# A change to a kernel

A Trainium2 kernel in Tile for eight cores. Each change is traced through the code before it is run; then its result is given, and at the end why.

## The inputs

From the reference program:

~~~python
D_MODEL = 1024
BATCH = 1
SEQ = 256
DEPTH = 1
CHUNK = 64
WINDOW = 128
WINDOW_CHUNKS = WINDOW // CHUNK
HEAD_DIM = 64
N_Q_HEADS = D_MODEL // HEAD_DIM
N_KV_HEADS = 2
GQA_GROUP = N_Q_HEADS // N_KV_HEADS
ATTN_DIM = N_Q_HEADS * HEAD_DIM
KV_DIM = N_KV_HEADS * HEAD_DIM
POOL_WINDOWS = (2, 4, 8, 16)
N_POOL_GROUPS = len(POOL_WINDOWS)
POOL_DIM = D_MODEL // 2
POOL_GROUP_DIM = POOL_DIM // N_POOL_GROUPS
SPLITS = [ATTN_DIM, ATTN_DIM + KV_DIM, ATTN_DIM + 2 * KV_DIM,
          ATTN_DIM + 2 * KV_DIM + POOL_DIM, ATTN_DIM + 2 * KV_DIM + POOL_DIM + D_MODEL]
IN_DIM = ATTN_DIM + 2 * KV_DIM + POOL_DIM + 2 * D_MODEL
N_EXPERTS = 32
TOP_K = 4
D_FF = D_MODEL
SWIGLU_ALPHA = 1.702
SWIGLU_LIMIT = 7.0
MOE_BLOCK = 256
LN_EPS = 1e-5
DEEPNORM_ALPHA = (2 * DEPTH) ** 0.25
DEEPNORM_BETA = (8 * DEPTH) ** -0.25
NEG_INF = -1e30
kernel_name = "hybrid_swa_sink_pool_moe_deepnorm"
_drawn_inputs = setup_float32
def setup_float32(seed: int = 0) -> dict:
    key = jax.random.key(0)
    ks = jax.random.split(key, 20)
    L, D = DEPTH, D_MODEL
    nrm = lambda k, shape, s: jax.random.normal(k, shape, jnp.float32) * s
    return {
        "x": nrm(ks[0], (BATCH, SEQ, D), 1.0),
        "w_in": nrm(ks[1], (L, D, IN_DIM), D ** -0.5),
        "b_in": nrm(ks[2], (L, IN_DIM), 0.01),
        "sinks": nrm(ks[3], (L, N_Q_HEADS), 0.5),
        "w_o_attn": nrm(ks[4], (L, ATTN_DIM, D), ATTN_DIM ** -0.5),
        "w_pool_mix": nrm(ks[5], (L, N_POOL_GROUPS, POOL_GROUP_DIM, POOL_GROUP_DIM), POOL_GROUP_DIM ** -0.5),
        "pool_scale": 1.0 + nrm(ks[6], (L, POOL_DIM), 0.02),
        "w_o_pool": nrm(ks[7], (L, POOL_DIM, D), POOL_DIM ** -0.5),
        "w_out": nrm(ks[8], (L, D, D), DEEPNORM_BETA * D ** -0.5),
        "ln1_g": 1.0 + nrm(ks[9], (L, D), 0.02),
        "ln1_b": nrm(ks[10], (L, D), 0.02),
        "w_router": nrm(ks[11], (L, D, N_EXPERTS), D ** -0.5),
        "b_router": nrm(ks[12], (L, N_EXPERTS), 0.01),
        "w_gu": nrm(ks[13], (L, N_EXPERTS, D, 2 * D_FF), D ** -0.5),
        "b_gu": nrm(ks[14], (L, N_EXPERTS, 2 * D_FF), 0.01),
        "w_down": nrm(ks[15], (L, N_EXPERTS, D_FF, D), DEEPNORM_BETA * D_FF ** -0.5),
        "b_down": nrm(ks[16], (L, N_EXPERTS, D), 0.01),
        "ln2_g": 1.0 + nrm(ks[17], (L, D), 0.02),
        "ln2_b": nrm(ks[18], (L, D), 0.02),
    }
def setup_float32(seed=0):
    import zlib
    import numpy as np
    out = dict(_drawn_inputs(seed))
    spreads = {}
    factors = {'b_in': 8.0,
     'sinks': 8.0,
     'pool_scale': 4.711,
     'b_router': 3.417,
     'b_gu': 8.0,
     'b_down': 8.0,
     'ln2_g': 2.872,
     'ln2_b': 2.903}
    for name, (base, spread) in spreads.items():
        noise = np.random.default_rng([zlib.crc32(name.encode()), seed]).standard_normal(out[name].shape)
        drawn = base * np.exp(spread * noise) if base else spread * noise
        out[name] = __import__('jax').numpy.asarray(drawn.astype(out[name].dtype))
    for name, factor in factors.items():
        out[name] = (out[name] * factor).astype(out[name].dtype)
    return out
def setup_inputs():
    return {k: jnp.asarray(v).astype(jnp.bfloat16) for k, v in setup_float32(0).items()}
~~~

## The kernel

This version passes the check below. Parts that the changes do not touch are left out, as marked.

~~~python
import numpy as np
from concourse import mybir
import concourse.bass as bass
bf = mybir.dt.bfloat16
f32 = mybir.dt.float32
u32 = mybir.dt.uint32
Act = mybir.ActivationFunctionType
ALU = mybir.AluOpType
AX = mybir.AxisListType
ALPHA = 2.0 ** 0.25
EPS = 1e-5
CAP = 64
NEG = -1e30
def input_shard_spec():
    A = ("core_a", "core_b", "hbm")
    return {
        "w_gu": (None, A, None, None),
        "w_down": (None, A, None, None),
        "b_gu": (None, A, None),
        "b_down": (None, A, None),
        "w_o_attn": (None, None, A),
        "w_o_pool": (None, None, A),
        "w_out": (None, A, None),
    }
def pool_table():
    import ml_dtypes
    t = np.arange(128)[:, None]
    t2 = np.arange(128)[None, :]
    res = []
    for w in (2, 4, 8, 16):
        band = ((t <= t2) & (t > t2 - w)).astype(np.float64)
        eye = (t == t2).astype(np.float64)
        b00 = band / np.minimum(t2 + 1, w) - eye
        b01 = (t > t2 + 128 - w).astype(np.float64) / w
        b11 = band / w - eye
        full = np.concatenate([b00, b01, b11], 1).astype(np.float32)
        hi = full.astype(ml_dtypes.bfloat16)
        lo = (full - hi.astype(np.float32))[:, :16].astype(ml_dtypes.bfloat16)
        res.append(np.concatenate([hi, lo], 1))
    return np.stack(res, 0)
def kernel(tc, ins, outs):
    nc = tc.nc
    out = outs[0][0]
    sync_dep = mybir.DependencyInfo(mybir.DependencyClass.Sync, mybir.DependencyReason.DATA)
    pid = nc.partition_id()
# ... lines 46 to 52 stand in the diff
        x1_all = cp.tile([128, 8, 256], bf, name="x1_all")
        g_all = cp.tile([128, 2, 32], bf, name="g_all")
        m_in = cp.tile([128, 8, 256], bf, name="m_in")
        out_all = cp.tile([128, 8, 256], bf, name="out_all")
        shared = [r_all[:], o_all[:], h_in[:], x1_all[:], g_all[:], m_in[:], out_all[:]]
        stream = []
        DEPTH = 3
        def bulk(out_ap, in_ap):
            ins_ = nc.sync.dma_start(out=out_ap, in_=in_ap)
            if len(stream) >= DEPTH:
                tc.add_manual_dep(ins_.ins, stream[-DEPTH].ins.name, sync_dep, reason="throttle")
            stream.append(ins_)
            return ins_
        mp_cm = tc.sbuf_pool(name="mx", bufs=1)
        mp = mp_cm.__enter__()
        xs = mp.tile([128, 2, 1024], bf, name="xs")
        x_r = ins["x"][0].rearrange("(a p) f -> p a f", p=128)
        for a in range(2):
            bulk(xs[:, a, :], x_r[:, a, :])
        w_in = ins["w_in"][0].rearrange("(kt p) n -> p kt n", p=128)
        kvh = pid // 4
# ... lines 74 to 96 stand in the diff
        small(gt[:], g_tab[bass.ds(pid // 2, 1), :, :].rearrange("o p f -> (o p) f"))
# ... lines 98 to 103 stand in the diff
        small(psc4[:], ins["pool_scale"].rearrange("o (g p) -> (o g) p", p=128))
        wo_p = mp.tile([128, 4, 128], bf, name="wo_p")
        bulk(wo_p[:], ins["w_o_pool"][0].rearrange("(kt p) n -> p kt n", p=128))
        wo_a = mp.tile([128, 8, 128], bf, name="wo_a")
        bulk(wo_a[:], ins["w_o_attn"][0].rearrange("(p kt) n -> p kt n", p=128))
# ... lines 109 to 131 stand in the diff
        ones = cp.tile([128, 256], bf, name="ones")
# ... lines 133 to 150 stand in the diff
        nc.gpsimd.affine_select(out=idb[:], in_=ones[:, 0:128], pattern=[[-1, 128]], compare_op=ALU.is_equal,
                                fill=0.0, base=0, channel_multiplier=1)
        nc.gpsimd.affine_select(out=tri[:], in_=ones[:, 0:128], pattern=[[1, 128]], compare_op=ALU.is_ge,
                                fill=0.0, base=0, channel_multiplier=-1)
        nc.vector.tensor_copy(idf[:], idb[:])
        nc.gpsimd.affine_select(out=sel4[:], in_=ones[0:4, 0:128], pattern=[[1, 128]], compare_op=ALU.is_ge,
                                fill=0.0, base=0, channel_multiplier=-32)
        nc.gpsimd.affine_select(out=sel4[:], in_=sel4[:], pattern=[[-1, 128]], compare_op=ALU.is_ge,
                                fill=0.0, base=31, channel_multiplier=32)
        nc.gpsimd.affine_select(out=sele[:], in_=ones[0:4, 0:256].rearrange("p (e c) -> p e c", e=4),
                                pattern=[[1, 4], [0, 64]], compare_op=ALU.is_equal,
                                fill=0.0, base=0, channel_multiplier=-1)
# ... lines 163 to 174 stand in the diff
            for j in range(4):
# ... lines 176 to 196 stand in the diff
                inc = cc.remote_dma_broadcast_einops(dst, src, remote_sem=sem[i], **kw)
                cc.wait_inc(sem[i], inc, acquire=[dst_buf])
            xT = mp.tile([128, 8, 256], bf, name="xT")
            for g in range(2):
                pt = pp.tile([128, 4, 256], bf, name="ps")
                for i in range(4):
                    kt = g * 4 + i
                    for a in range(2):
# ... lines 205 to 228 stand in the diff
                    nc.tensor.matmul(pu[:, a, :], xT[:, kt, a * 128:(a + 1) * 128], W["u"][:, kt, :], start=(kt == 0), stop=False)
                nc.tensor.matmul(pu[:, a, :], ones[0:1, 0:128], brow["u"], start=False, stop=True)
            u_sb = mp.tile([128, 2, 64], bf, name="u_sb")
            nc.vector.tensor_copy(u_sb[:], pu[:])
            pr = pp.tile([64, 256], f32, name="ps")
            nc.tensor.matmul(pr[:, 0:128], u_sb[:, 0, :], gt[:, 0:128], start=True, stop=True)
            nc.tensor.matmul(pr[:, 0:16], u_sb[:, 0, :], gt[:, 384:400], start=False, stop=True, skip_group_check=True)
            nc.tensor.matmul(pr[:, 128:256], u_sb[:, 0, :], gt[:, 128:256], start=True, stop=False)
            nc.tensor.matmul(pr[:, 128:256], u_sb[:, 1, :], gt[:, 256:384], start=False, stop=True)
# ... lines 238 to 265 stand in the diff
                if n == 0:
                    nc.tensor.matmul(psS[:, 0, 0:64], ql, kT[:, 0:64], start=True, stop=True)
                else:
                    nc.tensor.matmul(psS[:, n, :], ql, kT[:, (n - 1) * 64:(n + 1) * 64], start=True, stop=True)
            mx = cp.tile([128, 4], f32, name="mx")
            nc.vector.tensor_reduce(out=mx[:, 0:1], in_=psS[:, 0, 0:64], axis=AX.X, op=ALU.max)
            nc.vector.tensor_reduce(out=mx[:, 1:4], in_=psS[:, 1:4, :], axis=AX.X, op=ALU.max)
            nm = cp.tile([128, 4], f32, name="nm")
            nc.vector.tensor_scalar(out=nm[:], in0=mx[:], scalar1=0.125, scalar2=snk[:, 0:1], op0=ALU.mult, op1=ALU.max)
            nc.vector.tensor_scalar(out=nm[:], in0=nm[:], scalar1=-1.0, scalar2=None, op0=ALU.mult)
            p_sb = mp.tile([128, 4, 128], bf, name="p_sb")
            den = cp.tile([128, 4], f32, name="den")
            esk = cp.tile([128, 4], f32, name="esk")
            for n in range(4):
                kk = 64 if n == 0 else 128
                nc.scalar.activation(out=p_sb[:, n, 0:kk], in_=psS[:, n, 0:kk], func=Act.Exp, bias=nm[:, n:n + 1],
                                     scale=0.125, accum_out=den[:, n:n + 1])
            nc.scalar.activation(out=esk[:], in_=nm[:], func=Act.Exp, bias=snk[:, 0:1], scale=1.0)
            nc.vector.tensor_tensor(out=den[:], in0=den[:], in1=esk[:], op=ALU.add)
            nc.vector.reciprocal(den[:], den[:])
            for n in range(4):
                kk = 64 if n == 0 else 128
                nc.vector.tensor_scalar(out=p_sb[:, n, 0:kk], in0=p_sb[:, n, 0:kk], scalar1=den[:, n:n + 1],
                                        scalar2=None, op0=ALU.mult)
            pT_ps = pp.tile([128, 4, 128], bf, name="ps")
            pT = mp.tile([128, 4, 128], bf, name="pT")
            nc.tensor.transpose(pT_ps[0:64, 0, :], p_sb[:, 0, 0:64], idb[:])
            for n in range(1, 4):
                nc.tensor.transpose(pT_ps[:, n, :], p_sb[:, n, :], idb[:])
            nc.scalar.copy(pT[0:64, 0, :], pT_ps[0:64, 0, :])
            nc.vector.tensor_copy(pT[:, 1:4, :], pT_ps[:, 1:4, :])
            po = pp.tile([128, 4, 2, 64], f32, name="ps")
            for n in range(4):
                kk = 64 if n == 0 else 128
                vi = max(n - 1, 0)
                nc.tensor.matmul(po[:, n, :, :].rearrange("p a b -> p (a b)"),
                                 v_sb[0:kk, vi, :, :].rearrange("p a b -> p (a b)"),
                                 pT[0:kk, n, :], start=True, stop=True)
            oT = mp.tile([128, 256], bf, name="oT")
            for h in range(2):
                sl = slice(h * 64, (h + 1) * 64)
                eng = nc.vector.tensor_copy if h == 0 else nc.scalar.copy
                eng(oT[sl, :].rearrange("p (n q) -> p n q", n=4), po[sl, :, h, :])
            exchange(1, o_all[:], oT[:], o_all[:], repeat="R (p k) f -> S (R p) k f", sizes=dict(p=16, k=8))
            pgt = pp.tile([128, 2, 256], f32, name="ps")
            proj_t(lambda kt: W["ga"][:, kt, :], brow["ga"], pgt[:, 0, :])
# ... lines 312 to 317 stand in the diff
                for h in range(2):
                    nc.tensor.matmul(pm[:], wmix[:, 2 * g + h, :], r_all[:, 2 * g + h, :], start=(h == 0), stop=(h == 1))
                nc.vector.tensor_scalar(out=ym[:, g, :], in0=pm[:], scalar1=psc[:, g:g + 1], scalar2=None, op0=ALU.mult)
            pyp = pp.tile([128, 256], f32, name="ps")
            for g in range(4):
                nc.tensor.matmul(pyp[:], wo_p[:, g, :], ym[:, g, :], start=(g == 0), stop=(g == 3))
            t2 = mp.tile([128, 256], f32, name="t2")
            nc.vector.scalar_tensor_tensor(out=t2[:], in0=th[:, 1, :], scalar=1.0, in1=pyp[:], op0=ALU.add, op1=ALU.mult)
            pya = pp.tile([128, 256], f32, name="ps")
            for kt in range(8):
                nc.tensor.matmul(pya[:], wo_a[:, kt, :], o_all[:, kt, :], start=(kt == 0), stop=(kt == 7))
            t1 = mp.tile([128, 256], f32, name="t1")
            nc.vector.scalar_tensor_tensor(out=t1[:], in0=th[:, 0, :], scalar=1.0, in1=pya[:], op0=ALU.add, op1=ALU.mult)
            mg = mp.tile([128, 256], bf, name="mg")
            nc.vector.tensor_tensor(out=mg[:], in0=t1[:], in1=t2[:], op=ALU.add)
            hp = mp.tile([128, 4, 2, 256], bf, name="hp")
            for a in range(2):
                for h in range(2):
                    ph = pp.tile([128, 2, 256], f32, name="ps")
                    nc.tensor.matmul(ph[:].rearrange("p a b -> p (a b)"), mg[:, a * 128:(a + 1) * 128],
                                     w_out[:, h * 512:(h + 1) * 512], start=True, stop=True)
                    if h == 0:
                        nc.vector.tensor_scalar(out=hp[:, 2 * h:2 * h + 2, a, :], in0=ph[:], scalar1=0.5, scalar2=None, op0=ALU.mult)
# ... lines 341 to 381 stand in the diff
            ptx = pp.tile([128, 2, 128], f32, name="ps")
            for j in range(2):
                nc.tensor.transpose(ptx[:, j, :], x1[:, j * 128:(j + 1) * 128], idf[:])
            x1T = cp.tile([128, 2, 128], f32, name="x1T")
            nc.scalar.copy(x1T[:], ptx[:])
            plg = pp.tile([32, 32], f32, name="ps")
            for q in range(4):
                for j in range(2):
                    nc.tensor.matmul(plg[:], x1T[:, j, q * 32:(q + 1) * 32], wr[:, 2 * q + j, :],
                                     start=(q == 0 and j == 0), stop=False)
            nc.tensor.matmul(plg[:], onef[:], br[:], start=False, stop=True)
            lg = cp.tile([32, 32], f32, name="lg")
            nc.vector.tensor_copy(lg[:], plg[:])
            v8 = cp.tile([32, 8], f32, name="v8")
            i8 = cp.tile([32, 8], u32, name="i8")
            nc.vector.max(out=v8[:], in_=lg[:])
            nc.vector.max_index(out=i8[:], in_max=v8[:], in_values=lg[:])
            nv0 = cp.tile([32, 1], f32, name="nv0")
            nc.vector.tensor_scalar(out=nv0[:], in0=v8[:, 0:1], scalar1=-1.0, scalar2=None, op0=ALU.mult)
            e4 = cp.tile([32, 4], f32, name="e4")
            se = cp.tile([32, 1], f32, name="se")
            nc.scalar.activation(out=e4[:], in_=v8[:, 0:4], func=Act.Exp, bias=nv0[:, 0:1], scale=1.0, accum_out=se[:, 0:1])
# ... lines 404 to 406 left out
            nc.vector.tensor_scalar(out=e4[:], in0=e4[:], scalar1=se[:, 0:1], scalar2=None, op0=ALU.mult)
            gk = ep.tile([32, 4, 32], f32, name="gk")
            for k in range(4):
                nc.vector.tensor_scalar(out=gk[:, k, :], in0=iota0[:], scalar1=i4[:, k:k + 1], scalar2=e4[:, k:k + 1],
                                        op0=ALU.is_equal, op1=ALU.mult)
            gown32 = cp.tile([32, 32], bf, name="gown32")
            g32f = cp.tile([32, 32], f32, name="g32f")
            nc.vector.tensor_reduce(out=g32f[:], in_=gk[:].rearrange("p k e -> p e k"), axis=AX.X, op=ALU.add)
            nc.vector.tensor_copy(gown32[:], g32f[:])
            exchange(4, g_all[:], gown32[:], g_all[:], repeat="R (a p) e -> S (R p) a e", sizes=dict(a=2, p=16))
            go = cp.tile([128, 2, 4], bf, name="go")
            pid_v = nc.vector.partition_id()
            nc.vector.tensor_copy(go[:], g_all[:, :, bass.ds(pid_v * 4, 4)])
            mk = cp.tile([128, 2, 4], bf, name="mk")
            nc.vector.tensor_scalar(out=mk[:], in0=go[:], scalar1=0.0, scalar2=None, op0=ALU.is_gt)
            ppos = pp.tile([128, 2, 4], f32, name="ps")
            nc.tensor.matmul(ppos[:, 0, :], tri[:], mk[:, 0, :], start=True, stop=True)
            nc.tensor.matmul(ppos[:, 1, :], ones[:, 0:128], mk[:, 0, :], start=True, stop=False)
            nc.tensor.matmul(ppos[:, 1, :], tri[:], mk[:, 1, :], start=False, stop=True)
            pmk = cp.tile([128, 2, 4], bf, name="pmk")
            nc.vector.tensor_tensor(out=pmk[:], in0=ppos[:], in1=mk[:], op=ALU.mult)
            P = ep.tile([128, 2, 4, CAP], bf, name="P")
            PG = ep.tile([128, 2, 4, CAP], bf, name="PG")
            nc.vector.tensor_tensor(out=P[:].rearrange("p a e c -> p (a e) c"),
                                    in0=iota1[:, None, :].broadcast_to([128, 8, CAP]),
                                    in1=pmk[:].rearrange("p a e -> p (a e)")[:, :, None].broadcast_to([128, 8, CAP]),
                                    op=ALU.is_equal)
            nc.vector.tensor_tensor(out=PG[:].rearrange("p a e c -> p (a e) c"),
                                    in0=P[:].rearrange("p a e c -> p (a e) c"),
                                    in1=go[:].rearrange("p a e -> p (a e)")[:, :, None].broadcast_to([128, 8, CAP]),
                                    op=ALU.mult)
            xg = ep.tile([128, 8, 4, CAP], bf, name="xg")
            for q in range(4):
                pg = pp.tile([128, 2, 256], f32, name="ps")
                for j in range(2):
                    for a in range(2):
                        nc.tensor.matmul(pg[:, j, :], x1_all[:, 2 * q + a, j * 128:(j + 1) * 128],
                                         P[:, a, :, :].rearrange("p e c -> p (e c)"), start=(a == 0), stop=(a == 1))
                eng = nc.vector.tensor_copy if q % 2 == 0 else nc.scalar.copy
                eng(xg[:, 2 * q:2 * q + 2, :, :].rearrange("p k e c -> p k (e c)"), pg[:])
            pgo = pp.tile([4, 2, 128], bf, name="ps")
            for a in range(2):
                nc.tensor.transpose(pgo[:, a, :], go[:, a, :], idb[:])
            goT = ep.tile([4, 2, 128], bf, name="goT")
            nc.vector.tensor_copy(goT[:], pgo[:])
            pst = pp.tile([128, 4, 2, 128], bf, name="ps")
            PGd = ep.tile([128, 2, 4, 2, CAP], bf, name="PGd")
            for a in range(2):
                nc.gpsimd.tensor_copy(PGd[:, a], PG[:, a, :, None, :].broadcast_to([128, 4, 2, CAP]))
            for e in range(4):
                for a in range(2):
                    nc.tensor.transpose(pst[:, e, a, :], PGd[:, a, e, :, :].rearrange("p h c -> p (h c)"), idb[:])
# ... lines 459 to 464 stand in the diff
                for g in range(2):
                    pb = pp.tile([128, 512], f32, name="ps")
                    for h in range(2):
                        c0 = g * 1024 + h * 512
                        nc.tensor.matmul(pb[h * 64:(h + 1) * 64, :], sele[:, e, :], bgu[:, c0:c0 + 512],
                                         start=True, stop=False, skip_group_check=True)
                    pgu[e].append(pb)
                for kt in range(8):
                    for g in range(2):
                        for h in range(2):
                            c0 = g * 1024 + h * 512
                            nc.tensor.matmul(pgu[e][g][h * 64:(h + 1) * 64, :], xg[:, kt, e, :],
                                             gu_t[e, kt][:, c0:c0 + 512],
                                             start=False, stop=(kt == 7), skip_group_check=True)
            def swiglu(e):
                gs = e2.tile([128, 512], f32, name="gs")
                nc.vector.tensor_scalar(out=gs[:], in0=pgu[e][0][:], scalar1=0.5, scalar2=3.5, op0=ALU.mult, op1=ALU.min)
                tg = e2.tile([128, 512], f32, name="tg")
                nc.scalar.activation(out=tg[:], in_=gs[:], func=Act.Tanh, scale=1.702)
                us = e2.tile([128, 512], f32, name="us")
                nc.vector.tensor_scalar(out=us[:], in0=pgu[e][1][:], scalar1=7.0, scalar2=-7.0, op0=ALU.min, op1=ALU.max)
                nc.vector.scalar_tensor_tensor(out=gs[:], in0=tg[:], scalar=1.0, in1=gs[:], op0=ALU.add, op1=ALU.mult)
                ac = e2.tile([128, 512], bf, name="ac")
                nc.vector.scalar_tensor_tensor(out=ac[:], in0=us[:], scalar=1.0, in1=gs[:], op0=ALU.add, op1=ALU.mult)
                pat = pp.tile([128, 4, 128], bf, name="ps")
                for j in range(4):
                    nc.tensor.transpose(pat[:, j, :], ac[:, j * 128:(j + 1) * 128], idb[:])
                aT = e2.tile([128, 4, 2, 64], bf, name="aT")
                nc.scalar.copy(aT[:].rearrange("p j h c -> p j (h c)"), pat[:])
                aTs[e] = aT
            def down(e):
                py = pp.tile([128, 512], f32, name="ps")
                for hh in range(2):
                    for j in range(4):
                        kt = hh * 4 + j
                        for h in range(2):
                            nc.tensor.matmul(py[h * 64:(h + 1) * 64, :], aTs[e][:, j, hh, :],
                                             dn_t[e, kt][:, h * 512:(h + 1) * 512], start=(kt == 0), stop=(kt == 7),
                                             skip_group_check=True)
                ys = ep.tile([128, 512], bf, name=f"ys{e}")
                nc.vector.tensor_copy(ys[:], py[:])
                yss[e] = ys
            def combine(e):
                for a in range(2):
                    for h in range(2):
                        sl = slice(h * 64, (h + 1) * 64)
                        nc.tensor.matmul(acc[a, h][:], ST[sl, e, a, :], yss[e][sl, :], start=False, stop=True,
                                         skip_group_check=True)
            gate_up(0)
            swiglu(0)
# ... lines 515 to 550 stand in the diff
~~~

## The check

Each version is built for the chip and then run in the instruction-level simulator with its race detector on. The run must end, and the outputs must be finite and agree with the reference within bounds. A version can fail by a data race, a semaphore race, a deadlock, NaN or inf, wrong values, a read of memory that it has not written, or a refusal by the build. The simulator fills memory that was never written with NaN and refuses most reads of bytes that still belong to an earlier tile. Tile gives a tile its slot at its first write; tiles of one tag take their slots in the order in which the code first writes them, while other ready work may be reordered; a deadlock over slots is found when the kernel is built.

## Change 1, to the kernel above

~~~diff
--- before.py
+++ after.py
@@ -46,7 +46,7 @@
     g_tab = nc.inline_tensor(pool_table(), name="pool_table")
     with tc.sbuf_pool(name="c", bufs=1) as cp, tc.sbuf_pool(name="wst", bufs=14) as wp, \
             tc.sbuf_pool(name="s", bufs=1) as sp, \
-            tc.psum_pool(name="ps", bufs=8) as pp:
+            tc.psum_pool(name="ps", bufs=4) as pp, tc.psum_pool(name="pa", bufs=4) as pa:
         r_all = cp.tile([64, 8, 256], bf, name="r_all")
         o_all = cp.tile([128, 8, 256], bf, name="o_all")
         h_in = cp.tile([128, 8, 256], bf, name="h_in")
@@ -74,23 +74,21 @@
         b_in = ins["b_in"]
         W = {}
         bvec = mp.tile([1, 576], bf, name="bvec")
+        sk = mp.tile([1, 2], bf, name="sk")
         def small(o, i):
             nc.sync.dma_start(out=o, in_=i)
         W["q"] = mp.tile([128, 8, 128], bf, name="w_q")
         bulk(W["q"][:], w_in[:, :, bass.ds(pid * 128, 128)])
+        small(bvec[0:1, 0:128], b_in[0:1, bass.ds(pid * 128, 128)])
+        small(bvec[0:1, 128:256].rearrange("o (a n) -> o a n", a=2),
+              b_in[0:1, 1024:1280].rearrange("o (a n) -> o a n", a=2)[:, :, bass.ds(kvh * 64, 64)])
+        small(sk[:], ins["sinks"][0:1, bass.ds(pid * 2, 2)])
         for i, nm in enumerate("kv"):
             W[nm] = mp.tile([128, 8, 64], bf, name="w_" + nm)
             bulk(W[nm][:], w_in[:, :, bass.ds(1024 + i * 128 + kvh * 64, 64)])
-        small(bvec[0:1, 0:128], b_in[0:1, bass.ds(pid * 128, 128)])
-        small(bvec[0:1, 128:256].rearrange("o (a n) -> o a n", a=2),
-              b_in[0:1, 1024:1280].rearrange("o (a n) -> o a n", a=2)[:, :, bass.ds(kvh * 64, 64)])
         small(bvec[0:1, 256:320], b_in[0:1, bass.ds(1280 + pid * 64, 64)])
-        small(bvec[0:1, 320:576].rearrange("o (a n) -> o a n", a=2),
-              b_in[0:1, 1792:3840].rearrange("o (a n) -> o a n", a=2)[:, :, bass.ds(pid * 128, 128)])
         brow = {"q": bvec[0:1, 0:128], "k": bvec[0:1, 128:192], "v": bvec[0:1, 192:256], "u": bvec[0:1, 256:320],
                 "ga": bvec[0:1, 320:448], "gp": bvec[0:1, 448:576]}
-        sk = mp.tile([1, 2], bf, name="sk")
-        small(sk[:], ins["sinks"][0:1, bass.ds(pid * 2, 2)])
         W["u"] = mp.tile([128, 8, 64], bf, name="w_u")
         bulk(W["u"][:], w_in[:, :, bass.ds(1280 + pid * 64, 64)])
         gt = mp.tile([128, 400], bf, name="gt")
@@ -98,6 +96,9 @@
         for i, nm in enumerate(("ga", "gp")):
             W[nm] = mp.tile([128, 8, 128], bf, name="w_" + nm)
             bulk(W[nm][:], w_in[:, :, bass.ds(1792 + 1024 * i + pid * 128, 128)])
+            if i == 0:
+                small(bvec[0:1, 320:576].rearrange("o (a n) -> o a n", a=2),
+                      b_in[0:1, 1792:3840].rearrange("o (a n) -> o a n", a=2)[:, :, bass.ds(pid * 128, 128)])
         wmix = mp.tile([64, 8, 128], bf, name="wmix")
         bulk(wmix[:], ins["w_pool_mix"][0].rearrange("g (h p) n -> p (g h) n", p=64))
         psc4 = mp.tile([4, 128], bf, name="psc4")
@@ -109,23 +110,21 @@
         w_out = mp.tile([128, 1024], bf, name="w_out")
         bulk(w_out[:], ins["w_out"][0])
         vec4 = mp.tile([4, 4, 256], bf, name="vec4")
+        wr_b = cp.tile([128, 8, 32], bf, name="wr_b")
+        br_b = cp.tile([1, 32], bf, name="br_b")
+        bgu = cp.tile([4, 2048], bf, name="bgu")
+        bdn = cp.tile([4, 1024], bf, name="bdn")
+        x_own = cp.tile([128, 256], bf, name="x_own")
+        x_o = ins["x"][0].rearrange("(a s p) (q f) -> q a p s f", a=2, p=16, q=4)
+        pend = []
         for i, nm in enumerate(("ln1_g", "ln1_b", "ln2_g", "ln2_b")):
-            small(vec4[:, i, :], ins[nm].rearrange("o (q f) -> (o q) f", q=4))
-        wr_b = cp.tile([128, 8, 32], bf, name="wr_b")
-        small(wr_b[:], ins["w_router"][0].rearrange("(kt p) n -> p kt n", p=128))
-        br_b = cp.tile([1, 32], bf, name="br_b")
-        small(br_b[:], ins["b_router"][0:1, :])
-        bgu = cp.tile([4, 2048], bf, name="bgu")
-        small(bgu[:], ins["b_gu"][0])
-        bdn = cp.tile([4, 1024], bf, name="bdn")
-        small(bdn[:], ins["b_down"][0])
-        x_own = cp.tile([128, 256], bf, name="x_own")
-        x_o = ins["x"][0].rearrange("(a s p) (q f) -> a q p s f", a=2, p=16, q=4)
-        def load_x_own():
-            for q in range(4):
-                for a in range(2):
-                    j = q * 2 + a
-                    small(x_own[j * 16:(j + 1) * 16, :], x_o[a, q][:, bass.ds(pid, 1), :].rearrange("p s f -> p (s f)"))
+            pend.append((vec4[:, i, :], ins[nm].rearrange("o (q f) -> (o q) f", q=4)))
+        for j in range(8):
+            pend.append((x_own[j * 16:(j + 1) * 16, :], x_o[j // 2, j % 2][:, bass.ds(pid, 1), :].rearrange("p s f -> p (s f)")))
+        pend.append((wr_b[:], ins["w_router"][0].rearrange("(kt p) n -> p kt n", p=128)))
+        pend.append((br_b[:], ins["b_router"][0:1, :]))
+        pend.append((bgu[:], ins["b_gu"][0]))
+        pend.append((bdn[:], ins["b_down"][0]))
         idb = cp.tile([128, 128], bf, name="idb")
         idf = cp.tile([128, 128], f32, name="idf")
         tri = cp.tile([128, 128], bf, name="tri")
@@ -133,18 +132,21 @@
         sel4 = cp.tile([4, 128], bf, name="sel4")
         sele = cp.tile([4, 4, 64], bf, name="sele")
         m32 = cp.tile([128, 4, 32], f32, name="m32")
+        m32n = cp.tile([128, 4, 32], f32, name="m32n")
+        sel = cp.tile([128, 2, 32], bf, name="sel")
         m32a = cp.tile([128, 32], f32, name="m32a")
         iota1 = cp.tile([128, CAP], bf, name="iota1")
         iota0 = cp.tile([32, 32], f32, name="iota0")
+        onef = cp.tile([1, 32], f32, name="onef")
         neghalf = cp.tile([128, 1], f32, name="neghalf")
-        onef = cp.tile([1, 32], f32, name="onef")
+        nc.gpsimd.memset(neghalf[:], -0.5)
         selk = cp.tile([1, 2, 128], bf, name="selk")
         nc.gpsimd.memset(ones[:], 1.0)
-        nc.gpsimd.memset(neghalf[:], -0.5)
         nc.gpsimd.memset(onef[:], 1.0)
-        epsv = cp.tile([128, 2], f32, name="epsv")
-        nc.vector.memset(epsv[:, 0:1], 0.0)
+        epsv = cp.tile([128, 3], f32, name="epsv")
+        nc.vector.memset(epsv[:], 0.0)
         nc.vector.memset(epsv[:, 1:2], EPS)
+        nc.vector.memset(sel[:], 0.0)
         nc.gpsimd.memset(selk[:], 0.0)
         nc.gpsimd.memset(selk[:, 0, 0:64], 1.0)
         nc.gpsimd.memset(selk[:, 1, 64:128], 1.0)
@@ -163,12 +165,13 @@
         nc.vector.tensor_reduce(out=m32a[:], in_=idf[:].rearrange("p (i m) -> p m i", i=4), axis=AX.X, op=ALU.add)
         nc.vector.tensor_scalar(out=m32[:], in0=m32a[:, None, :].broadcast_to([128, 4, 32]), scalar1=1.0 / 1024,
                                 scalar2=None, op0=ALU.mult)
+        nc.vector.tensor_scalar(out=m32n[:], in0=m32[:], scalar1=-1.0, scalar2=None, op0=ALU.mult)
+        for a in range(2):
+            with nc.allow_low_precision("0/1 values"):
+                nc.vector.tensor_reduce(out=sel[:, a, a * 16:(a + 1) * 16], in_=idf[:].rearrange("p (r m) -> p m r", r=8),
+                                        axis=AX.X, op=ALU.add)
         nc.gpsimd.iota(iota1[:], pattern=[[1, CAP]], base=1, channel_multiplier=0, allow_small_or_imprecise_dtypes=True)
         nc.gpsimd.iota(iota0[:], pattern=[[1, 32]], base=0, channel_multiplier=0, allow_small_or_imprecise_dtypes=True)
-        wr = cp.tile([128, 8, 32], f32, name="wr")
-        nc.vector.tensor_copy(wr[:], wr_b[:])
-        br = cp.tile([1, 32], f32, name="br")
-        nc.vector.tensor_copy(br[:], br_b[:])
         gu_t, dn_t = {}, {}
         def load_gu(e):
             src = ins["w_gu"][0, e].rearrange("(kt p) n -> p kt n", p=128)
@@ -176,21 +179,30 @@
                 t = wp.tile([128, 2, 2048], bf, name="wt")
                 for i in range(2):
                     bulk(t[:, i, :], src[:, 2 * j + i, :])
+                    for _ in range(3):
+                        if pend:
+                            small(*pend.pop(0))
                     gu_t[e, 2 * j + i] = t[:, i, :]
         def load_dn(e):
             src = ins["w_down"][0, e].rearrange("(kt p) n -> p kt n", p=128)
             for j in range(2):
-                t = wp.tile([128, 4, 1024], bf, name="wt")
-                for i in range(2):
-                    bulk(t[:, 2 * i:2 * i + 2, :], src[:, 4 * j + 2 * i:4 * j + 2 * i + 2, :])
-                for i in range(4):
-                    dn_t[e, 4 * j + i] = t[:, i, :]
+                if e < 3:
+                    t = wp.tile([128, 4, 1024], bf, name="wt")
+                    for i in range(2):
+                        bulk(t[:, 2 * i:2 * i + 2, :], src[:, 4 * j + 2 * i:4 * j + 2 * i + 2, :])
+                    for i in range(4):
+                        dn_t[e, 4 * j + i] = t[:, i, :]
+                else:
+                    t = wp.tile([128, 8, 512], bf, name="wt")
+                    for i in range(2):
+                        q = 2 * j + i
+                        bulk(t[:, :, i * 256:(i + 1) * 256], src[:, :, q * 256:(q + 1) * 256])
+                        dn_t[e, "q", q] = t[:, :, i * 256:(i + 1) * 256]
         load_gu(0)
-        load_x_own()
         load_dn(0)
         load_gu(1)
         load_dn(1)
-        cc_cm = tc.collective(replica_groups=[list(range(8))], shared_outs=shared, sems=7)
+        cc_cm = tc.collective(replica_groups=[list(range(8))], shared_outs=shared, sems=9)
         with cc_cm as cc:
             sem = list(cc.sems)
             def exchange(i, dst, src, dst_buf, **kw):
@@ -205,24 +217,37 @@
                         nc.tensor.transpose(pt[:, i, a * 128:(a + 1) * 128], xs[:, a, kt * 128:(kt + 1) * 128], idb[:])
                 nc.vector.tensor_copy(xT[:, g * 4:g * 4 + 2, :], pt[:, 0:2, :])
                 nc.scalar.copy(xT[:, g * 4 + 2:g * 4 + 4, :], pt[:, 2:4, :])
-            gb = cp.tile([128, 4, 256], f32, name="gb")
-            for i in range(2):
-                pg = pp.tile([128, 2, 256], f32, name="ps")
-                for k in range(2):
-                    nc.tensor.matmul(pg[:, k, :], sel4[:], vec4[:, 2 * i + k, :], start=True, stop=True)
-                nc.scalar.copy(gb[:, 2 * i:2 * i + 2, :], pg[:])
-            psc = cp.tile([128, 4], f32, name="psc")
             snk = cp.tile([128, 1], f32, name="snk")
-            pq = pp.tile([128, 8], f32, name="ps")
-            nc.tensor.matmul(pq[:, 0:4], psc4[:], idb[0:4, 0:4], start=True, stop=True)
+            pq = pa.tile([128, 8], f32, name="ps")
             for k in range(2):
                 nc.tensor.matmul(pq[:, 4:5], selk[:, k, :], sk[:, k:k + 1], start=(k == 0), stop=(k == 1))
-            nc.vector.tensor_copy(psc[:], pq[:, 0:4])
             nc.vector.tensor_copy(snk[:], pq[:, 4:5])
             def proj_t(w_ap, b_ap, ps_ap):
                 for kt in range(8):
                     nc.tensor.matmul(ps_ap, w_ap(kt), xT[:, kt, :], start=(kt == 0), stop=False)
                 nc.tensor.matmul(ps_ap, b_ap, ones[0:1, 0:256], start=False, stop=True)
+            qblk = mp.tile([128, 4, 2, 64], bf, name="qblk")
+            nc.gpsimd.memset(qblk[:], 0.0)
+            pqk = pp.tile([128, 2, 256], f32, name="ps")
+            proj_t(lambda kt: W["q"][:, kt, :], brow["q"], pqk[:, 0, :])
+            for h in range(2):
+                sl = slice(h * 64, (h + 1) * 64)
+                for kt in range(8):
+                    nc.tensor.matmul(pqk[sl, 1, :], W["k"][:, kt, :], xT[:, kt, :], start=(kt == 0), stop=False)
+                nc.tensor.matmul(pqk[sl, 1, :], brow["k"], ones[0:1, 0:256], start=False, stop=True)
+            kT = mp.tile([128, 256], bf, name="kT")
+            for h in range(2):
+                sl = slice(h * 64, (h + 1) * 64)
+                nc.vector.tensor_copy(qblk[sl, :, h, :], pqk[sl, 0, :].rearrange("p (n q) -> p n q", n=4))
+            nc.scalar.copy(kT[:], pqk[:, 1, :])
+            v_sb = mp.tile([128, 3, 2, 64], bf, name="v_sb")
+            pv = pp.tile([128, 3, 64], f32, name="ps")
+            for i in range(3):
+                for kt in range(8):
+                    nc.tensor.matmul(pv[:, i, :], xT[:, kt, i * 64:i * 64 + 128], W["v"][:, kt, :], start=(kt == 0), stop=False)
+                nc.tensor.matmul(pv[:, i, :], ones[0:1, 0:128], brow["v"], start=False, stop=True)
+            for h in range(2):
+                nc.vector.tensor_copy(v_sb[:, :, h, :], pv[:])
             pu = pp.tile([128, 2, 64], f32, name="ps")
             for a in range(2):
                 for kt in range(8):
@@ -238,28 +263,6 @@
             r_sb = mp.tile([64, 256], bf, name="r_sb")
             nc.vector.tensor_copy(r_sb[:], pr[:])
             exchange(0, r_all[:], r_sb[:], r_all[:], repeat="R p f -> S p R f")
-            qblk = mp.tile([128, 4, 2, 64], bf, name="qblk")
-            nc.gpsimd.memset(qblk[:], 0.0)
-            pqk = pp.tile([128, 2, 256], f32, name="ps")
-            proj_t(lambda kt: W["q"][:, kt, :], brow["q"], pqk[:, 0, :])
-            wk2 = mp.tile([128, 8, 2, 64], bf, name="wk2")
-            bk2 = mp.tile([1, 2, 64], bf, name="bk2")
-            nc.gpsimd.tensor_copy(wk2[:], W["k"][:, :, None, :].broadcast_to([128, 8, 2, 64]))
-            nc.gpsimd.tensor_copy(bk2[:], brow["k"][:, None, :].broadcast_to([1, 2, 64]))
-            proj_t(lambda kt: wk2[:, kt, :, :].rearrange("p a b -> p (a b)"), bk2[:].rearrange("p a b -> p (a b)"), pqk[:, 1, :])
-            kT = mp.tile([128, 256], bf, name="kT")
-            for h in range(2):
-                sl = slice(h * 64, (h + 1) * 64)
-                nc.vector.tensor_copy(qblk[sl, :, h, :], pqk[sl, 0, :].rearrange("p (n q) -> p n q", n=4))
-            nc.scalar.copy(kT[:], pqk[:, 1, :])
-            v_sb = mp.tile([128, 3, 2, 64], bf, name="v_sb")
-            pv = pp.tile([128, 3, 64], f32, name="ps")
-            for i in range(3):
-                for kt in range(8):
-                    nc.tensor.matmul(pv[:, i, :], xT[:, kt, i * 64:i * 64 + 128], W["v"][:, kt, :], start=(kt == 0), stop=False)
-                nc.tensor.matmul(pv[:, i, :], ones[0:1, 0:128], brow["v"], start=False, stop=True)
-            for h in range(2):
-                nc.vector.tensor_copy(v_sb[:, :, h, :], pv[:])
             psS = pp.tile([128, 4, 128], f32, name="ps")
             for n in range(4):
                 ql = qblk[:, n, :, :].rearrange("p a b -> p (a b)")
@@ -312,6 +315,10 @@
             proj_t(lambda kt: W["gp"][:, kt, :], brow["gp"], pgt[:, 1, :])
             th = mp.tile([128, 2, 256], f32, name="th")
             nc.scalar.activation(out=th[:], in_=pgt[:], func=Act.Tanh, scale=0.5)
+            psc = cp.tile([128, 4], f32, name="psc")
+            pq2 = pa.tile([128, 8], f32, name="ps")
+            nc.tensor.matmul(pq2[:, 0:4], psc4[:], idb[0:4, 0:4], start=True, stop=True)
+            nc.vector.tensor_copy(psc[:], pq2[:, 0:4])
             ym = mp.tile([128, 4, 256], bf, name="ym")
             for g in range(4):
                 pm = pp.tile([128, 256], f32, name="ps")
@@ -341,41 +348,56 @@
                     else:
                         nc.scalar.mul(hp[:, 2 * h:2 * h + 2, a, :], ph[:], 0.5)
             def a2a(i, dst, src):
-                exchange(i, dst[:], src[:].rearrange("p q a f -> p (q a) f"), dst[:],
-                         rearrange="R (S p) k f -> S (k p) R f")
-            def ln_stage(src_all, resid, gi, y):
+                exchange(i, dst, src, dst, rearrange="R (S p) k f -> S (R p) k f")
+            def ln_sum(src, resid, st, z, q0, q1):
+                sl = slice(q0 * 32, q1 * 32)
                 ph = pp.tile([128, 256], f32, name="ps")
-                for r in range(8):
-                    nc.tensor.matmul(ph[:], idb[:], src_all[:, r, :], start=(r == 0), stop=(r == 7))
-                z = sp.tile([128, 256], f32, name="z")
-                st = sp.tile([128, 2], f32, name="st")
-                nc.vector.scalar_tensor_tensor(out=z[:], in0=resid, scalar=ALPHA, in1=ph[:], op0=ALU.mult, op1=ALU.add,
-                                               accum_out=st[:, 0:1])
+                for q in range(q0, q1):
+                    for a in range(2):
+                        nc.tensor.matmul(ph[q * 32:(q + 1) * 32, :], sel[:, a, :], src[:, 2 * q + a, :],
+                                         start=(a == 0), stop=(a == 1), skip_group_check=True)
+                nc.vector.scalar_tensor_tensor(out=z[sl, :], in0=resid[sl, :], scalar=ALPHA, in1=ph[sl, :], op0=ALU.mult,
+                                               op1=ALU.add, accum_out=st[sl, 0:1])
                 jk = sp.tile([128, 256], f32, name="jk")
-                nc.scalar.activation(out=jk[:], in_=z[:], func=Act.Square, accum_out=st[:, 1:2])
-                pst = pp.tile([128, 2], f32, name="ps")
-                nc.tensor.matmul(pst[:], m32[:].rearrange("p a b -> p (a b)"), st[:], start=True, stop=True)
-                ms = sp.tile([128, 2], f32, name="ms")
-                nc.vector.tensor_tensor(out=ms[:], in0=pst[:], in1=epsv[:], op=ALU.add)
+                nc.scalar.activation(out=jk[sl, :], in_=z[sl, :], func=Act.Square, accum_out=st[sl, 1:2])
+            def ln_finish(st, z, gi, y):
+                pst = pp.tile([128, 4], f32, name="ps")
+                nc.tensor.matmul(pst[:, 2:3], m32n[:].rearrange("p a b -> p (a b)"), st[:, 0:1], start=True, stop=True)
+                nc.tensor.matmul(pst[:, 0:2], m32[:].rearrange("p a b -> p (a b)"), st[:], start=True, stop=True)
+                ms = sp.tile([128, 3], f32, name="ms")
+                nc.vector.tensor_tensor(out=ms[:], in0=pst[:, 0:3], in1=epsv[:], op=ALU.add)
                 ve = sp.tile([128, 1], f32, name="ve")
-                nc.vector.scalar_tensor_tensor(out=ve[:], in0=ms[:, 0:1], scalar=ms[:, 0:1], in1=ms[:, 1:2],
-                                               op0=ALU.mult, op1=ALU.subtract)
-                nc.vector.tensor_scalar(out=ve[:], in0=ve[:], scalar1=-1.0, scalar2=EPS, op0=ALU.mult, op1=ALU.max)
+                nc.vector.scalar_tensor_tensor(out=ve[:], in0=ms[:, 0:1], scalar=ms[:, 2:3], in1=ms[:, 1:2],
+                                               op0=ALU.mult, op1=ALU.add)
                 rs = sp.tile([128, 1], f32, name="rs")
+                nc.vector.tensor_scalar(out=ve[:], in0=ve[:], scalar1=EPS, scalar2=None, op0=ALU.max)
                 nc.gpsimd.tensor_tensor(out=rs[:], in0=ve[:], in1=neghalf[:], op=ALU.pow)
                 zn = sp.tile([128, 256], f32, name="zn")
                 nc.vector.scalar_tensor_tensor(out=zn[:], in0=z[:], scalar=ms[:, 0:1], in1=gb[:, gi, :],
                                                op0=ALU.subtract, op1=ALU.mult)
                 nc.vector.scalar_tensor_tensor(out=y, in0=zn[:], scalar=rs[:, 0:1], in1=gb[:, gi + 1, :],
                                                op0=ALU.mult, op1=ALU.add)
-            a2a(2, h_in, hp)
+            a2a(2, h_in[:], hp[:].rearrange("p q a f -> p (q a) f"))
+            gb = cp.tile([128, 4, 256], f32, name="gb")
+            for i in range(2):
+                pg = pp.tile([128, 2, 256], f32, name="ps")
+                for k in range(2):
+                    nc.tensor.matmul(pg[:, k, :], sel4[:], vec4[:, 2 * i + k, :], start=True, stop=True)
+                nc.scalar.copy(gb[:, 2 * i:2 * i + 2, :], pg[:])
+            wr = cp.tile([128, 8, 32], f32, name="wr")
+            nc.vector.tensor_copy(wr[:], wr_b[:])
+            br = cp.tile([1, 32], f32, name="br")
+            nc.vector.tensor_copy(br[:], br_b[:])
             mp_cm.__exit__(None, None, None)
             ep_cm = tc.sbuf_pool(name="me", bufs=1, reuse_waits="tile")
             ep = ep_cm.__enter__()
             e2_cm = tc.sbuf_pool(name="me2", bufs=2, reuse_waits="tile")
             e2 = e2_cm.__enter__()
             x1 = cp.tile([128, 256], f32, name="x1")
-            ln_stage(h_in, x_own[:], 0, x1[:])
+            st1 = sp.tile([128, 2], f32, name="st")
+            z1 = sp.tile([128, 256], f32, name="z")
+            ln_sum(h_in, x_own, st1, z1, 0, 4)
+            ln_finish(st1, z1, 0, x1[:])
             x1b = cp.tile([128, 256], bf, name="x1b")
             nc.vector.tensor_copy(x1b[:], x1[:])
             exchange(3, x1_all[:], x1b[:], x1_all[:], repeat="R (k p) f -> S (R p) k f", sizes=dict(k=8, p=16))
@@ -459,6 +481,10 @@
             ST = ep.tile([128, 4, 2, 128], bf, name="ST")
             nc.vector.tensor_copy(ST[:], pst[:])
             acc = {}
+            for a in range(2):
+                for h in range(2):
+                    acc[a, h] = pa.tile([128, 512], f32, name="ps")
+                    nc.tensor.matmul(acc[a, h][:], goT[:, a, :], bdn[:, h * 512:(h + 1) * 512], start=True, stop=True)
             pgu, aTs, yss = {}, {}, {}
             def gate_up(e):
                 pgu[e] = []
@@ -515,36 +541,53 @@
             load_gu(2)
             gate_up(1)
             down(0)
+            combine(0)
             load_dn(2)
             swiglu(1)
             load_gu(3)
             gate_up(2)
             down(1)
+            combine(1)
             load_dn(3)
             swiglu(2)
+            down(2)
+            combine(2)
             gate_up(3)
-            down(2)
             swiglu(3)
-            for a in range(2):
-                for h in range(2):
-                    acc[a, h] = pp.tile([128, 512], f32, name="ps")
-                    nc.tensor.matmul(acc[a, h][:], goT[:, a, :], bdn[:, h * 512:(h + 1) * 512], start=True, stop=True)
-            for e in range(3):
-                combine(e)
-            down(3)
-            combine(3)
             op = ep.tile([128, 4, 2, 256], bf, name="op")
-            for a in range(2):
-                for h in range(2):
-                    eng = nc.vector.tensor_copy if h == 0 else nc.scalar.copy
-                    eng(op[:, 2 * h:2 * h + 2, a, :], acc[a, h][:].rearrange("p (q f) -> p q f", q=2))
-            a2a(5, m_in, op)
+            st2 = sp.tile([128, 2], f32, name="st")
+            z2 = sp.tile([128, 256], f32, name="z")
+            for q in range(4):
+                py = pp.tile([128, 128], f32, name="ps")
+                for hh in range(2):
+                    for j in range(4):
+                        for h in range(2):
+                            nc.tensor.matmul(py[h * 64:(h + 1) * 64, :], aTs[3][:, j, hh, :],
+                                             dn_t[3, "q", q][:, hh * 4 + j, h * 128:(h + 1) * 128],
+                                             start=(hh == 0 and j == 0), stop=(hh == 1 and j == 3), skip_group_check=True)
+                ysq = e2.tile([128, 128], bf, name="ysq")
+                nc.vector.tensor_copy(ysq[:], py[:])
+                for a in range(2):
+                    for h in range(2):
+                        sl = slice(h * 64, (h + 1) * 64)
+                        c0 = (q % 2) * 256 + h * 128
+                        nc.tensor.matmul(acc[a, q // 2][:, c0:c0 + 128], ST[sl, 3, a, :], ysq[sl, :],
+                                         start=False, stop=True, skip_group_check=True)
+                    c0 = (q % 2) * 256
+                    eng = nc.vector.tensor_copy if a == 0 else nc.scalar.copy
+                    eng(op[:, q, a, :], acc[a, q // 2][:, c0:c0 + 256])
+                if q == 2:
+                    a2a(5, m_in[:, 0:6, :], op[:, 0:3].rearrange("p q a f -> p (q a) f"))
+            a2a(6, m_in[:, 6:8, :], op[:, 3:4].rearrange("p q a f -> p (q a) f"))
+            ln_sum(m_in, x1, st2, z2, 0, 3)
+            ln_sum(m_in, x1, st2, z2, 3, 4)
             yo = cp.tile([128, 256], bf, name="yo")
-            ln_stage(m_in, x1[:], 2, yo[:])
-            exchange(6, out_all[:], yo[:], out_all[:], repeat="R (k p) f -> S (R p) k f", sizes=dict(k=8, p=16))
+            ln_finish(st2, z2, 2, yo[:])
             o_r = out.rearrange("(a p) (q f) -> p q a f", a=2, q=4)
-            for q in range(4):
-                eng = nc.sync if q % 2 == 0 else nc.scalar
-                eng.dma_start(out=o_r[:, q], in_=out_all[:, 2 * q:2 * q + 2, :])
+            for i in range(2):
+                exchange(7 + i, out_all[:, 4 * i:4 * i + 4, :], yo[i * 64:(i + 1) * 64, :], out_all[:, 4 * i:4 * i + 4, :],
+                         repeat="R (k p) f -> S (R p) k f", sizes=dict(k=4, p=16))
+                for q in (2 * i, 2 * i + 1):
+                    nc.sync.dma_start(out=o_r[:, q], in_=out_all[:, 2 * q:2 * q + 2, :])
             e2_cm.__exit__(None, None, None)
             ep_cm.__exit__(None, None, None)
~~~

### Trace

1. Hunks in order.
 - PSUM: `pp` goes from 8 to 4 banks, and `pa` is new with 4.
 - Small loads are reordered; `sk` and `bvec` move; `pend` holds the deferred loads.
 - New constants: `m32n`, `sel`, and `epsv` widened to 3 columns. `wr` and `br` are cast later.
 - `load_dn(3)` is split by column quarter under the keys `dn_t[3,"q",q]`. Semaphores go from 7 to 9.
 - `gb` and `psc` move later. `wk2`/`bk2` are replaced by K matmuls into `pqk[sl, 1, :]`. Q/K/V come before the pool branch.
 - `a2a` uses a new layout; `ln_stage` becomes `ln_sum` plus `ln_finish`.
 - `acc` is filled before the experts, and `combine` follows each `down`. Expert 3 runs by quarters into `acc[a, q // 2]`. Exchanges 5 and 6 share `m_in`; 7 and 8 share `out_all`.

2. PSUM banks: do 4 + 4 suffice? `pa` first-writes in order: `pq`, `pq2`, then four `acc`. `pq` is last read by the `snk` copy and `pq2` by the `psc` copy, both earlier in program order, so `acc` gets four banks. In `pp`, `gate_up(0)` takes two, `pat` a third, `gate_up(1)` the fourth and one freed by `swiglu(0)`; `down(0)` takes another freed one. `gate_up(2)` needs `pgu[1]` and `pat` released, both by `swiglu(1)`. Every wait points backwards; no cycle over slots.

3. Are the deferred loads all issued before their reads? `pend` holds 4 + 8 + 4 = 16 items. `load_gu(0)` runs 4 × 2 trips popping up to 3, a capacity of 24, so all 16 go out within six trips. `vec4` is read by `gb`, `x_own` by `ln_sum`, `wr_b` by the `wr` copy, all later in the code. `bvec` columns 0:128, 128:256, 256:320 and 320:576 are each still loaded before the projections. `gb` reads `vec4` before `mp_cm.__exit__`. Covered.

4. Weight slots: 24 tiles of `wt` over 14 slots, each 4096 bf16 elements; `[128, 8, 512]` has the same size. Tiles 0–11 are loads for experts 0 and 1. `load_gu(2)` makes 12–15, the last two waiting on `gate_up(0)`. `load_gu(3)` (18–21) needs four of the six slots of `dn` 0 and `gu` 1, whose readers `down(0)` and `gate_up(1)` were issued earlier. `load_dn(3)` needs the other two. Closed. The keys `"q"` 0..3 are written with q = 2j + i and read as `dn_t[3, "q", q]`, kt = `hh * 4 + j`, as `down` orders kt.

5. K projection: `pqk` is one bank. Q's group ends before `pqk[0:64, 1, :]` starts. Its `start` clears bits, not data, on quadrants 0–1, so finished Q columns survive. Half 1 uses quadrants 2–3. All contractions begin at partition 0. Values match the old duplicated weights.

6. LayerNorm: the rearrange `R (S p) k f -> S (R p) k f` puts rank R's row p at partition 16R + p. `sel[:, a, a*16 + m]` is 1 where p mod 16 = m, from `idf` split as r=8; the other 16 columns are the zeros of `memset(sel[:], 0.0)`. Output row is q·32 + a·16 + p, which equals `x_own` row j·16 + p with j = 2q + a. Output partitions 0, 32, 64, 96 are column tiles of their own quadrants, so starts do not clear each other. Variance: `ms[:,2]` = −mean, `ve` = −mean² + E2 + EPS, as intended. `pst[:, 2:3]` is finished before the second start and keeps its data. `ln_sum(…,0,3)` and `(…,3,4)` together write all 128 rows of `st2` and `z2`.

7. Exchanges: indices 0 to 8, nine semaphores. `m_in[:, 0:6]` and `6:8` are disjoint, as are the halves of `out_all`; `yo[i*64:…]` with k=4, p=16 gives k = (2 values of q) × a, matching the output view. Source `op[:, 0:3]` is not written by the q=3 copies into `op[:, 3, a, :]`. No shared bytes are found here.

8. `acc` flags: the bias has `start=True` over all 512 columns and later matmuls have `start=False`, so they add. `goT`, `ST` and `bdn` are written earlier. In `combine`, rows `sl` of half h go to `acc[a, h]`: row tile 0 writes bank `acc[a,0]`, row tile 64 writes `acc[a,1]`. No bank receives both combine row tiles.

9. Expert 3's combine: do its row tiles still keep apart? The line is `nc.tensor.matmul(acc[a, q // 2][:, c0:c0 + 128], ST[sl, 3, a, :], ysq[sl, :], start=False, …)`.
 - q=0, a=0: h=0 contracts partitions 0:64 into columns 0:128 of `acc[0,0]`; h=1 contracts partitions 64:128 into columns 128:256 of the same `acc[0,0]`.
 - q=2, a=1: both go to `acc[1,1]`, columns 0:128 and 128:256.
 - q=3, a=1: both go to `acc[1,1]`, columns 256:384 and 384:512.
 Each pair is adjacent on TensorE, and each output covers all 128 partitions, hence all four quadrants of one bank.

10. Could something order that pair? Two matmuls on one engine get only queue order. The Trainium skill's tensor engine page states that matmuls in different row groups run concurrently, starting about 4 ns apart, with the later LDWEIGHTS pulled ahead. Its PSUM page states that two TensorE writes from different row tiles of one tiling mode into one bank and quadrant raise a collision, at four or more fp32 columns, disjoint columns included among colliding accesses generally. Here there are 128 columns each. No instruction of another engine sits between h=0 and h=1; the copies into `op` come only after both. Completion in program order does not prevent overlap. The collision stands.

11. The copies: `acc[0, q//2]` is read by VectorE and `acc[1, q//2]` by ScalarE, different banks. The q=1 matmul into the same bank as the q=0 copy is a two-engine pair on one tensor and is serialised. `py` uses full 128-row contraction with column tiles, so it is unaffected. `ysq` at `bufs=2` with four uses waits on earlier matmuls.

12. Weighing: values, slots, loads and semaphores trace through. The one fault is the expert-3 combine, where row tiles 0 and 64 write one bank back to back, in all eight (q, a) pairs. It would be met as a PSUM bank conflict. The remaining doubt is whether the simulator's detector sees overlap between two TensorE row tiles; if not, the numbers would be right. Forecast: a PSUM bank conflict.

Verdict before the run: it fails with a data race (chance of passing: 42 in 100).

### Result

The version failed with a data race.

~~~text
concourse.bass_interp.WorkerRaceCondition: Worker process crashed during simulation: 1 (exit code 1), 2 (exit code 1), 3 (exit code 1), 4 (exit code 1), 5 (exit code 1), 6 (exit code 1), 7 (exit code 1), 8 (exit code 1)
Worker 1 raised bass_rust.PsumBankConflict: PSUM bank conflict (core 0): PE WRITE(ps_655) and the earlier PE WRITE(ps_655) both use PSUM bank 5, partitions 0-31, and nothing orders them: the earlier instruction is PE instruction #897 and engine PE is only synchronized with PE instructions through #873. PSUM collision: two Tensor Engine matmuls from different row tiles (stationary operands at SBUF partitions 0 and 64, tiling mode 64x128) write the same PSUM bank quadrant (partitions 0-127 and 0-127) without ordering. The PE array runs different row tiles of one tiling mode concurrently; on trn2 [cut]
Prior Instruction I-1006 :  PE Matmult wait:S[DVE_88]>=91 out=[dt.float32@ps_655_set:[[512, 128], [1, 128]]] in=[dt.bfloat16@ysq_1004_set:[[128, 64], [1, 128]], dt.bfloat16@ST_653_set+768:[[1024, 64], [1, 128]]] start_tensor_calc=False stop_tensor_calc=True tile_size=(64, 128) tile_position=(0, 0) ldweights=False  layer=timed_kernel
Current Instruction I-1007 :  PE Matmult out=[dt.float32@ps_655_set+128:[[512, 128], [1, 128]]] in=[dt.bfloat16@ysq_1004_set+8192:[[128, 64], [1, 128]], dt.bfloat16@ST_653_set+66304:[[1024, 64], [1, 128]]] start_tensor_calc=False stop_tensor_calc=True tile_size=(64, 128) tile_position=(64, 0) ldweights=False  update:S[PE_88]+=13 layer=timed_kernel
Prior Instruction Traceback:
File "kernel.py", line 574, in kernel
nc.tensor.matmul(acc[a, q // 2][:, c0:c0 + 128], ST[sl, 3, a, :], ysq[sl, :],
~~~

## Trying a fix

Step 9 found this fault: instructions 1006 and 1007 (`ps_655` columns 0 and 128, `ysq` offsets 0 and 8192, row tiles 0 and 64) are its h pair in bank 5. The repair gives each `acc` bank one row tile, as `combine` does. The message is cut.

~~~diff
--- before.py
+++ after.py
@@ -559,20 +559,17 @@
             z2 = sp.tile([128, 256], f32, name="z")
             for q in range(4):
-                py = pp.tile([128, 128], f32, name="ps")
+                py = pp.tile([128, 256], f32, name="ps")
+                sl = slice((q // 2) * 64, (q // 2 + 1) * 64)
                 for hh in range(2):
                     for j in range(4):
-                        for h in range(2):
-                            nc.tensor.matmul(py[h * 64:(h + 1) * 64, :], aTs[3][:, j, hh, :],
-                                             dn_t[3, "q", q][:, hh * 4 + j, h * 128:(h + 1) * 128],
-                                             start=(hh == 0 and j == 0), stop=(hh == 1 and j == 3), skip_group_check=True)
-                ysq = e2.tile([128, 128], bf, name="ysq")
-                nc.vector.tensor_copy(ysq[:], py[:])
+                        nc.tensor.matmul(py[sl, :], aTs[3][:, j, hh, :],
+                                         dn_t[3, "q", q][:, hh * 4 + j, :],
+                                         start=(hh == 0 and j == 0), stop=(hh == 1 and j == 3), skip_group_check=True)
+                ysq = e2.tile([128, 256], bf, name="ysq")
+                nc.vector.tensor_copy(ysq[sl, :], py[sl, :])
                 for a in range(2):
-                    for h in range(2):
-                        sl = slice(h * 64, (h + 1) * 64)
-                        c0 = (q % 2) * 256 + h * 128
-                        nc.tensor.matmul(acc[a, q // 2][:, c0:c0 + 128], ST[sl, 3, a, :], ysq[sl, :],
-                                         start=False, stop=True, skip_group_check=True)
                     c0 = (q % 2) * 256
+                    nc.tensor.matmul(acc[a, q // 2][:, c0:c0 + 256], ST[sl, 3, a, :], ysq[sl, :],
+                                     start=False, stop=True, skip_group_check=True)
                     eng = nc.vector.tensor_copy if a == 0 else nc.scalar.copy
                     eng(op[:, q, a, :], acc[a, q // 2][:, c0:c0 + 256])
~~~

Quarters 0 and 1 now contract partitions 0:64 into `acc[a, 0]`, quarters 2 and 3 contract 64:128 into `acc[a, 1]`. This matches `combine`, so no bank receives both row tiles. `py` takes 1 KiB of its bank; `ysq` grows by 512 bytes over two buffers, and the printed tiles of `me` and `me2` stay smaller than those of `mx`. The later LayerNorm and exchanges 5 to 8 have not been shown clean, which is the main doubt. Chance of passing: 80 in 100.

The patched version passed the check.

The run bears out the cause and patch in the simulator; the patched version was not run on a chip. The patch cures the fault: each `acc` bank receives expert products from one row tile, with no wait added. The bias matmul from `goT` still contracts from partition 0 into `acc[a, 1]` too, so that bank is not written from one row position alone; `combine(0)` comes after it and waits for the copy of `down(0)`'s result into `ys`, which orders the two. Expert 3 keeps its quarters and both exchanges. It gives up the pairing of two column tiles in `py`: in each quarter, eight matmuls of 256 columns in one column tile replace sixteen of 128. No other printed place shows the slip.

## Why change 1 failed

The rule that decides is in the message and on the Trainium skill's PSUM page: different row tiles of one tiling mode may not write one bank and quadrant without synchronisation, and queue order on TensorE is not that.

The old `combine` kept to it because half h of the contraction wrote its own bank, `acc[a, h]`.

A chip would be harmed: the skill records error 1004 for such writes at four or more fp32 columns, and these have 128.

The trace in hindsight. The forecast was right. Steps 9 and 10 decided it: they set the two `sl` halves on one bank and found only queue order between them. Step 8 rightly explained why `combine` is safe.

Step 2 is false in one detail: `gate_up(2)` needs only two of the four `pp` banks, and the `py` bank of `down(0)` is released by the copy into `ys`, so it does not need both `pgu[1]` and `pat`; the conclusion that every wait points backwards stands. Step 10's "disjoint columns included among colliding accesses generally" stretches the page, which states disjoint columns for pairs of different engines; the message settles it for row tiles.

The doubt in step 12 about the detector is settled: it reports two TensorE row tiles. The patched version keeps the lines that steps 3 and 5 to 7 trace, and it passed, which bears out their conclusions in the simulator only.

To carry over. When a change makes matmuls from different row tiles of one tiling mode, here at SBUF partitions 0 and 64, land in one PSUM tile, check that they write different banks or different quadrants, or that a wait or an explicit drain orders them; disjoint columns and queue order do not separate them.
